# A change to a kernel

A Trainium2 kernel in raw Bass. Each change is traced through the code before it is run; then its result is given, and at the end why.

## The inputs

From the reference program:

~~~python
D_MODEL = 1024
BATCH = 1
SEQ = 1024
DEPTH = 2
DEC_BATCH = 8
DEC_SEQ = 16
PAST_LEN = 512
CHUNK = 64
QBLOCK = 128
EPS = 1e-6
NEG = -1e30
CONV_W = 256
CONV_K = 3
MLA_HEADS = 4
Q_LORA = 256
KV_LORA = 128
QK_NOPE = 128
QK_ROPE = 64
V_HEAD = 128
MLA_W = MLA_HEADS * V_HEAD
MLA_THETA = 10000.0
MLA_SCALE = (QK_NOPE + QK_ROPE) ** -0.5
SWA_HEADS = 4
SWA_KV_HEADS = 2
SWA_G = SWA_HEADS // SWA_KV_HEADS
SWA_HD = 64
SWA_W = SWA_HEADS * SWA_HD
WINDOW = 128
SWA_CACHE = WINDOW - CHUNK
SWA_THETA = 150000.0
D_MIX = CONV_W + MLA_W + SWA_W
IN_SIZES = (CONV_W, CONV_W, CONV_W, CONV_W,
            Q_LORA, KV_LORA, QK_ROPE, MLA_W,
            SWA_HEADS * SWA_HD, SWA_KV_HEADS * SWA_HD, SWA_KV_HEADS * SWA_HD, SWA_W)
D_IN = sum(IN_SIZES)
kernel_name = "hybrid_stream_conv_mla_swasink_step"
_drawn_inputs = setup_inputs
def setup_inputs(seed: int = 0) -> dict:
    key = jax.random.key(seed)
    ks = jax.random.split(key, 21)
    def nrm(k, shape, scale):
        return jax.random.normal(k, shape, jnp.float32) * scale
    return {
        "x_prompt": nrm(ks[0], (BATCH, SEQ, D_MODEL), 1.0),
        "x_sample": nrm(ks[1], (DEC_BATCH, DEC_SEQ, D_MODEL), 1.0),
        "c_prompt": nrm(ks[2], (BATCH, D_MODEL), 1.0),
        "c_sample": nrm(ks[3], (DEC_BATCH, D_MODEL), 1.0),
        "cache_conv": nrm(ks[4], (DEPTH, DEC_BATCH, CONV_K - 1, CONV_W), 1.0),
        "cache_mla_ckv": nrm(ks[5], (DEPTH, DEC_BATCH, PAST_LEN, KV_LORA), 1.0),
        "cache_mla_krope": nrm(ks[6], (DEPTH, DEC_BATCH, PAST_LEN, QK_ROPE), 1.0),
        "cache_swa_k": nrm(ks[7], (DEPTH, DEC_BATCH, SWA_CACHE, SWA_KV_HEADS, SWA_HD), 1.0),
        "cache_swa_v": nrm(ks[8], (DEPTH, DEC_BATCH, SWA_CACHE, SWA_KV_HEADS, SWA_HD), 1.0),
        "norm_g": 1.0 + nrm(ks[9], (DEPTH, D_MODEL), 0.05),
        "w_mod": nrm(ks[10], (DEPTH, D_MODEL, 3 * D_MODEL), D_MODEL ** -0.5),
        "b_mod": nrm(ks[11], (DEPTH, 3 * D_MODEL), 0.01),
        "w_in": nrm(ks[12], (DEPTH, D_MODEL, D_IN), D_MODEL ** -0.5),
        "conv_w": nrm(ks[13], (DEPTH, CONV_K, CONV_W), CONV_K ** -0.5),
        "q_norm_g": 1.0 + nrm(ks[14], (DEPTH, Q_LORA), 0.05),
        "kv_norm_g": 1.0 + nrm(ks[15], (DEPTH, KV_LORA), 0.05),
        "w_uq": nrm(ks[16], (DEPTH, Q_LORA, MLA_HEADS * (QK_NOPE + QK_ROPE)), Q_LORA ** -0.5),
        "w_ukv": nrm(ks[17], (DEPTH, KV_LORA, MLA_HEADS * (QK_NOPE + V_HEAD)), KV_LORA ** -0.5),
        "swa_sink": nrm(ks[18], (DEPTH, SWA_HEADS), 1.0),
        "w_out": nrm(ks[19], (DEPTH, D_MIX, D_MODEL), D_MIX ** -0.5),
        "final_norm_g": 1.0 + nrm(ks[20], (D_MODEL,), 0.05),
    }
def setup_inputs(seed=0):
    import zlib
    import numpy as np
    out = dict(_drawn_inputs(seed))
    spreads = {}
    factors = {'cache_mla_krope': 3.418, 'q_norm_g': 8.0, 'swa_sink': 8.0}
    for name, (base, spread) in spreads.items():
        noise = np.random.default_rng([zlib.crc32(name.encode()), seed]).standard_normal(out[name].shape)
        drawn = base * np.exp(spread * noise) if base else spread * noise
        out[name] = __import__('jax').numpy.asarray(drawn.astype(out[name].dtype))
    for name, factor in factors.items():
        out[name] = (out[name] * factor).astype(out[name].dtype)
    return out
~~~

## The kernel

This version passes the check below. Parts that the changes do not touch are left out, as marked.

~~~python
import numpy as np
import concourse.bass as bass
from concourse import mybir
F32 = mybir.dt.float32
F32R = mybir.dt.float32r
BF16 = mybir.dt.bfloat16
ACT = mybir.ActivationFunctionType
ALU = mybir.AluOpType
AX = mybir.AxisListType
P = 128
D = 1024
KD = D // P
DEPTH = 2
SEQ, NB, TS = 1024, 8, 16
NTOK = SEQ + NB * TS
TILES = NTOK // P
ST = TILES - 1
PAST = 512
BLK = 384
NBLK = NTOK // BLK
# ... lines 21 to 28 left out
KV_KR, Q_LAT, M_G0, M_G1, S_Q, SK_SV, S_G, CV_H, CV_C, CV_B, CV_G = range(11)
PAIRS = [(1280, 192), (1024, 256), (1472, 256), (1728, 256), (1984, 256), (2240, 256), (2496, 256),
# ... lines 31 to 35 left out
T3, B11, B21, T2, T1, T4, B22, B12 = range(8)
# ... lines 37 to 40 left out
NSUM = NIN + 2 * NOUT
# ... lines 42 to 46 left out
ROPED = (2 * KV_KR + 1, 2 * S_Q, 2 * S_Q + 1, 2 * SK_SV)
# ... lines 48 to 110 left out
def side(t):
    return P_ORDER.index(t) % 2
# ... lines 113 to 134 left out
def steps(order, latents, copies):
    jobs, units, rows, tiles = range(NJOBS), range(NUNITS), range(N_GATE + N_SHIFT_SCALE), range(SPLIT_FROM, ST)
# ... lines 137 to 142 left out
    assert not any(todo[what] for what, _ in done), todo
    return done
TENSOR_STEPS = steps(TENSOR_ORDER, range(HEADS * NBLK), ())
SCALAR_STEPS = steps(SCALAR_ORDER, range(0, HEADS * NBLK, 2), [n for n in range(NUNITS) if COPIER[n] == 0])
# ... lines 147 to 153 stand in the diff
    def at(self, layer, k):
        return layer * self.per + k + self.first
class Lane:
    def __init__(self, eng, layer, own=None):
        self.eng, self.layer, self.own, self.count = eng, layer, own, {}
    def link(self, ins, sig=None):
        sig = sig or self.own
# ... lines 161 to 164 left out
def build(nc, io):
    H_AT, X_AT, G_AT, RAW_AT, SPL_AT, TAB_AT, ZT_AT, N_AT, SM_AT = (
        0, 73728, 115200, 152064, 168448, 184832, 194048, 203424, 221856)
    base = -(-nc.sbuf_base // 32) * 32
    def at(name, off, shape, dt=F32):
        return nc.alloc_sbuf_tensor_at(name, shape, dt, offset=base + off)
# ... lines 171 to 178 left out
    krT = at("krT", X_AT + 18432, [P, NTOK])
# ... lines 180 to 216 left out
    tab = at("tab", TAB_AT, [P, 2, NTOK])
    qas = at("qas", ZT_AT + 2048, [P, NB, 64])
    rot = at("rot", ZT_AT, [P, NTOK])
    svT = at("svT", ZT_AT + 4608, [P, NTOK])
# ... lines 221 to 298 left out
    tab_in = sg("rope_table_landed", 16 * 3, 16)
# ... lines 300 to 342 left out
    z_dve = sg("chunk_read_by_vector", NSUM, 1)
    roped = sg("rope_done", 4 + 2 * NBLK)
    halves_in = sg("swapped_rope_halves_landed", 16 * 4 * len(ROPED))
# ... lines 346 to 355 left out
    lat_c = sg("latents_normed", 3)
    q_bc = sg("sample_query_rstds_spread", 1)
    q_ok = sg("sample_queries_normed", 1)
    svt_T = sg("swa_values_turned", 3)
    svt_c = sg("swa_values_copied", 3)
# ... lines 361 to 434 left out
    def b3(t):
        return t.rearrange("p (n t) -> p n t", t=BLK)
# ... lines 437 to 446 left out
    def w_views(c, last, load=None):
        if c >= NIN:
            k = c - NIN
            s = plans[last][1][("out", k // 2) if k < NOUT else ("again", 0)]
            src = raw[:, s[0], :, (c % 2) * P:(c % 2 + 1) * P]
# ... lines 452 to 457 left out
        if pair in (S_Q, S_G):
            g = c % 2
            src = r.rearrange("p k (a g d) -> p k g a d", a=2, g=2)[:, :, g]
# ... lines 461 to 473 left out
    def rope_rows(c):
        return {2 * KV_KR + 1: krT[:], 2 * SK_SV: skT[:]}[c] if c // 2 != S_Q else sqT[:, c % 2, :]
# ... lines 476 to 512 left out
    with nc.Block() as block:
        @block.sync
        def _(sp):
# ... lines 516 to 518 left out
            def load_pair(layer, i, slot):
                c0, w = PAIRS[i]
                src = io["w_in"][layer].rearrange("(k p) n -> p k n", p=P)[:, :, c0:c0 + w]
                for ks in ((slice(4, 8), slice(0, 4)) if i == CV_H else (slice(0, KD),)):
                    sp.dma_start(raw[:, slot, ks, 0:w], src[:, ks]).then_inc(w_in[slot].sem, 16)
# ... lines 524 to 535 left out
            sp.dma_start(tab[:], io["c_rope"][0]).then_inc(tab_in.sem, 16)
            def layer(L, last):
# ... lines 538 to 553 left out
                def load(x):
                    kind, i = x
                    slot = plan[x][0]
                    before = [y for y in [("in", 0), ("in", 1)] + loads[:loads.index(x)] if plan[y][0] == slot][-1]
                    free(before)
                    sem = w_in[slot].sem
                    if kind in ("gate", "next"):
                        lm, col = (L, 2 * D + 256 * i) if kind == "gate" else (L + 1, 256 * i)
                        src = io["w_mod"][lm].rearrange("(k p) n -> p k n", p=P)[:, :, col:col + 256]
                        for ks in ((slice(4, 8), slice(0, 4)) if col == 0 else (slice(0, KD),)):
                            sp.dma_start(raw[:, slot, ks], src[:, ks]).then_inc(sem, 16)
                    elif kind == "in":
                        load_pair(L, i, slot)
                    elif kind == "after":
# ... lines 568 to 572 left out
                    else:
                        cols = slice(256 * i, 256 * i + 256)
                        src = io["w_out"][L, 0:768].rearrange("(k p) n -> p k n", p=P)[:, :, cols]
# ... lines 576 to 579 left out
                        sp.dma_start(raw[:, slot, 0:6, :], src).then_inc(sem, 16)
                def rope_table(which, used):
                    sp.wait_ge(roped.sem, roped.at(lane.layer, used))
                    sp.dma_start(tab[:], io["c_rope"][which]).then_inc(tab_in.sem, 16)
                def swap_halves(c):
                    sp.wait_ge(z_dve.sem, z_dve.at(lane.layer, c + 1))
# ... lines 586 to 592 stand in the diff
                        sp.wait_ge(qa_mm.sem, qa_mm.at(lane.layer, HEADS * NBLK))
                    elif b == 1:
                        sp.wait_ge(outs.sem, outs.at(lane.layer, 16 * N_STORES))
                    else:
# ... lines 597 to 600 left out
                for x_ in loads[:len(PAIRS) - 2]:
# ... lines 602 to 605 left out
                    elif x_ == ("in", M_G1 + 1):
                        sp.wait_ge(z_dve.sem, z_dve.at(lane.layer, 2 * M_G0 + 2))
                        sp.dma_start(mg_kept[:, 0:2], mg[:, 0:2]).then_inc(mg_out[0].sem, 16)
                    elif x_ == ("in", M_G1 + 2):
                        sp.wait_ge(z_dve.sem, z_dve.at(lane.layer, 2 * M_G1 + 2))
                        sp.dma_start(mg_kept[:, 2:4], mg[:, 2:4]).then_inc(mg_out[1].sem, 16)
                    elif x_ == ("in", S_G):
                        swap_halves(2 * S_Q)
                        swap_halves(2 * S_Q + 1)
                    elif x_ == ("in", CV_H):
                        swap_halves(2 * SK_SV)
                        sp.wait_ge(svt_c.sem, svt_c.at(lane.layer, 3))
# ... lines 618 to 622 left out
                for i in range(2):
                    sp.dma_start(sv_s[i][0:CH], io["cache_swa_v"][L, i]).then_inc(sws_in.sem, 16)
                    for j in range(4):
                        b = 4 * i + j
                        sp.dma_start(sv_s[i][CH:OWN_KEYS, j, :], sv[TS * b:TS * b + TS, ST, :]).then_inc(sws_in.sem, 16)
# ... lines 628 to 631 left out
                sp.wait_ge(lat_c.sem, lat_c.at(lane.layer, 3))
                sp.dma_start(io["mla_ckvT"][L], ckvT[:]).then_inc(outs.sem, 16)
                sp.dma_start(io["mla_kropeT"][L], krT[0:64, :]).then_inc(outs.sem, 16)
                sp.dma_start(io["swa_kT"][L], skT[:, SEQ - CH:NTOK]).then_inc(outs.sem, 16)
                sp.dma_start(io["swa_v"][L], sv[:, ST - 1:TILES, :]).then_inc(outs.sem, 16)
                sp.wait_ge(z_dve.sem, z_dve.at(lane.layer, 2 * CV_B + 1))
# ... lines 638 to 671 left out
                for k in range(KD):
                    sp.wait_ge(z_dve.sem, z_dve.at(lane.layer, NIN + k + 1))
# ... lines 674 to 676 left out
                for j, k in enumerate(ORDER_B):
                    sp.wait_ge(z_dve.sem, z_dve.at(lane.layer, NIN + NOUT + j + 1))
                    sp.dma_start(x_kept[:, k, COLS_A:], x[:, k, COLS_A:]).then_inc(x_out_b.sem, 16)
                    if j == 5:
                        load(("after", 1))
                        sp.dma_start(tab[:], io["c_rope"][0]).then_inc(tab_in.sem, 16)
# ... lines 683 to 697 left out
        def _(pool):
# ... lines 699 to 720 left out
            def layer(L, last):
# ... lines 722 to 724 left out
                def weight_sum(p, u):
                    n = UNITS * (p - WHOLE)
                    if u == T3:
                        s, count, _ = unit_view(p, B22, last)
                        pool.wait_ge(w_in[s].sem, w_in[s].at(lane.layer, count))
                        if n:
                            pool.wait_ge(u_used.sem, u_used.at(lane.layer, n - UNITS + T1 + 1))
                        else:
                            pool.wait_ge(z_done.sem, z_done.at(lane.layer, 2 * Q_LAT + 1))
                    elif u == T1:
                        pool.wait_ge(u_used.sem, u_used.at(lane.layer, n + T3 + 1))
                    elif u == T2:
                        if n:
                            pool.wait_ge(u_used.sem, u_used.at(lane.layer, n))
                        else:
                            pool.wait_ge(z_done.sem, z_done.at(lane.layer, 2 * Q_LAT + 2))
                    else:
                        pool.wait_ge(u_used.sem, u_used.at(lane.layer, n + B11 + 1))
                    of = lambda b: unit_view(p, b, last)[2]
                    a, b = {T3: lambda: (of(B22), of(B12)), T1: lambda: (of(B12), of(B11)),
                            T2: lambda: (of(B22), as_unit(p, unit_sum[T1 % RING_SLOTS])),
                            T4: lambda: (of(B21), as_unit(p, unit_sum[T2 % RING_SLOTS]))}[u]()
                    lane.link(pool.tensor_tensor(as_unit(p, unit_sum[u % RING_SLOTS]), a, b, ALU.subtract), w_sum)
                def latent_root(i):
                    pool.wait_ge(lat_mean.sem, lat_mean.at(lane.layer, i + 1))
                    pool.tensor_tensor(rstdl[:, i, :], meanl[:, i, :], mhalf[:], ALU.pow).then_inc(lat_rstd.sem, 1)
                weight_sum(WHOLE, T3)
                for p in range(WHOLE, len(PAIRS)):
# ... lines 753 to 763 stand in the diff
                add_squares(lane, sq_a, 0)
                rstd_a(lane)
                add_squares(lane, sq_b, KD)
# ... lines 767 to 776 left out
        @block.tensor
        def _(pe):
# ... lines 779 to 859 left out
            def layer(L, last):
# ... lines 861 to 877 left out
                def chunk(c, s):
                    pe.wait_ge(lo_w.sem, lo_w.at(lane.layer, c - 1))
                    pe.wait_ge(z_dve.sem, z_dve.at(lane.layer, c - 1))
# ... lines 881 to 892 left out
                def layer_0_in():
                    def tokens(n, q):
                        pe.wait_ge(lo_w.sem, lo_w.at(0, -1))
                        pe.wait_ge(lo_h.sem, FIRST.index((n, q)) + 1)
                        return products(0, [(n, n)], range(2 * q, 2 * q + 2))
                    def keys(n, q):
                        pe.wait_ge(lo_w.sem, lo_w.at(0, 0))
                        pe.wait_ge(lo_h.sem, FIRST.index((n, q)) + 1)
# ... lines 901 to 931 left out
                def first_in():
# ... lines 933 to 947 left out
                    pe.wait_ge(z_dve.sem, z_dve.at(lane.layer, 0))
# ... lines 949 to 953 left out
                def first_out():
                    pe.wait_ge(z_dve.sem, z_dve.at(lane.layer, NIN))
# ... lines 956 to 965 left out
                def out_a(k):
                    pe.wait_ge(lo_w.sem, lo_w.at(lane.layer, NWHOLE + k - 1))
                    pe.wait_ge(z_dve.sem, z_dve.at(lane.layer, NIN + k - 1))
                    s = k % 2
                    products(w_slot(NIN + k), [(n, 3 * s + n) for n in range(2)], range(KD)).then_inc(z_done.sem, 1)
                def out_b(j, spread=False):
# ... lines 972 to 977 left out
                    if j >= 2:
                        pe.wait_ge(z_dve.sem, z_dve.at(lane.layer, NIN + NOUT + j - 1))
# ... lines 980 to 992 left out
                def seven(p, then):
# ... lines 994 to 1006 left out
                    pe.wait_ge(z_dve.sem, z_dve.at(lane.layer, 2 * p - 1))
                    unit(T3)
                    area_products(T3, summed(S3), 1, True, True).then_inc(u_used.sem, 1)
                    then("T3")
                    unit(B11)
                    area_products(B11, plain(0, 0), 0, True, True).then_inc(p1_mm.sem, 1)
                    then("P1")
                    area_products(B11, plain(0, 2), 2, True, False).then_inc(u_used.sem, 1)
# ... lines 1015 to 1019 left out
                    area_products(B21, plain(1, 0), 0, True, True).then_inc(u_used.sem, 1)
                    then("B21")
                    pe.wait_ge(z_dve.sem, z_dve.at(lane.layer, 2 * p))
                    unit(T2)
                    area_products(T2, summed(S2), 4, True, True).then_inc(u_used.sem, 1)
                    then("T2")
                    unit(T1)
                    area_products(T1, summed(S1), 3, True, True).then_inc(u_used.sem, 1)
# ... lines 1028 to 1030 left out
                    area_products(T4, plain(1, 1), 1, True, True).then_inc(u_used.sem, 1)
# ... lines 1032 to 1036 left out
                    area_products(B22, summed(S4), 3, True, True).then_inc(u_used.sem, 1)
                    then("P3")
                    unit(B12)
                    area_products(B12, plain(0, 2), 5, False, True).then_inc(u_used.sem, 1)
                    then("B12")
# ... lines 1042 to 1055 left out
                def squares_turn(n):
# ... lines 1057 to 1062 left out
                    for i in range(4) if n < 2 else (1,):
                        mm = pe.transpose(psum[:, 6 + n % 2, tile(i)], mix[:, 1, tile(4 * n + i if n < 2 else ST)], ident[:])
                    mm.then_inc(qsq_T.sem, 1)
                def turn_latents(n):
# ... lines 1067 to 1070 left out
                    else:
                        pe.wait_ge(lat_c.sem, lat_c.at(lane.layer, 1))
                    for i in range(4 if n < 2 else 1):
                        mm = pe.transpose(psum[:, 6 + n % 2, tile(i)], lat_t[:, 4 * n + i, :], ident[:])
# ... lines 1075 to 1081 stand in the diff
                    if n:
# ... lines 1083 to 1089 stand in the diff
                def with_latents(after):
                    if after == "B11":
                        raw_turn(0)
                    elif after == "B21":
                        raw_turn(1)
                    elif after == "T2":
                        squares_turn(2)
                        raw_turn(2)
                    elif after == "T4":
                        squares_turn(0)
                        squares_turn(1)
                    elif after == "P3":
                        turn_latents(0)
# ... lines 1103 to 1109 stand in the diff
                def local_scores(t):
                    if t:
                        pe.wait_ge(expd_p.sem, expd_p.at(lane.layer, t))
# ... lines 1113 to 1119 stand in the diff
                        for b in range(NB):
                            i, strip = b // 4, slice(32 * (b % 4), 32 * (b % 4) + 32)
                            for kv, half in enumerate(HALVES):
                                mm = pe.matmul(local_s[strip, kv, P * i:P * i + OWN_KEYS],
                                               sq_s[half, b, :], sk_s[half, b, :],
                                               start=True, stop=True)
                    for i in range(2 if t < ST else 0):
                        for a in range(2):
                            first = t * P - CH if t and a == 0 else t * P
                            w = P if t or a else CH
                            q = slice(t * P + CH * a, t * P + CH * a + CH)
                            for kv, half in enumerate(HALVES):
                                to = local_s[HALVES[a], kv, P * i:P * i + P]
                                mm = pe.matmul(to[:, 0:w], sqT[half, i, q], skT[half, first:first + w],
                                               start=True, stop=True)
                                if w < P:
                                    mm = pe.matmul(to[:, w:P], edge[half.start:half.start + 1, 0:CH],
                                                   edge[half.start:half.start + 1, CH:], start=True, stop=True)
                    mm.then_inc(score_p.sem, 1)
                def local_turn(t):
# ... lines 1140 to 1142 left out
                    for h in range(HEADS):
                        w = P if t < ST else OWN_KEYS
# ... lines 1145 to 1147 left out
                def local_weigh(t):
                    pe.wait_ge(copied_p.sem, copied_p.at(lane.layer, t + 1))
                    if t == 1:
                        pe.wait_ge(svh_in.sem, svh_in.at(lane.layer, 64))
                    for b in range(NB if t == ST else 0):
                        i, j = divmod(b, 4)
                        for kv, half in enumerate(HALVES):
                            to = local_v[half, :].rearrange("p (g t) -> p g t", g=2)[:, :, TS * b:TS * b + TS]
                            mm = pe.matmul(to, sv_s[i][0:OWN_KEYS, j, half],
                                           pT_p[t % 2][0:OWN_KEYS, kv, P * i + 32 * j:P * i + 32 * j + 32],
                                           start=True, stop=True)
                    for a in range(2 if t < ST else 0):
                        v = sv_half[(t - 1) // 4][:, (t - 1) % 4, :] if t and a == 0 else sv[:, t, :]
                        q = slice(CH * a, CH * a + CH)
                        for kv, half in enumerate(HALVES):
                            mm = pe.matmul(local_v[half, :].rearrange("p (g t) -> p g t", g=2)[:, :, q], v[:, half],
                                           pT_p[t % 2][:, kv, :].rearrange("p (g t) -> p g t", g=2)[:, :, q],
                                           start=True, stop=True)
                    mm.then_inc(pv_p.sem, 1)
                def turned(n):
                    if n == 1:
                        pe.wait_ge(gated_p.sem, gated_p.at(lane.layer, TILES))
                    elif n == 2:
                        pe.wait_ge(turn_c.sem, turn_c.at(lane.layer, 1))
                    for i in range(4 if n < 2 else 1):
                        mm = pe.transpose(psum[:, 7 - n % 2, tile(i)], ckvT[:, tile(4 * n + i)], ident[:])
                    mm.then_inc(turn_T.sem, 1)
                def query_weights(k):
                    if k == 0:
                        s, count = plan[("ukv", 0)]
                        pe.wait_ge(w_in[s].sem, w_in[s].at(lane.layer, count))
                    pe.wait_ge(turn_c.sem, turn_c.at(lane.layer, 2 + k))
                    for h in range(HEADS):
                        mm = pe.matmul(psum[:, 6 + k, tile(h)], w_uqT[:, h, tile(k)], w_ukT[:, h, :], start=True, stop=True)
# ... lines 1182 to 1207 stand in the diff
                query_weights(0)
                query_weights(1)
                def ring_free(step):
                    what, m = RING[RING.index(step) - 4]
                    if what == "rope":
                        pe.wait_ge(roped.sem, roped.at(lane.layer, 4 + m + 1))
# ... lines 1214 to 1216 left out
                def q_rope(m):
                    n, j = divmod(m, 2)
                    if m == 0:
                        pe.wait_ge(up_lo.sem, up_lo.at(lane.layer, 1))
                        pe.wait_ge(z_dve.sem, z_dve.at(lane.layer, NIN - 1))
                    elif m == 3:
                        pe.wait_ge(z_dve.sem, z_dve.at(lane.layer, NIN))
# ... lines 1224 to 1244 left out
                def ring_read():
                    latent_queries(NBLK)
                    pe.wait_ge(roped.sem, roped.at(lane.layer, 4 + 2 * NBLK))
# ... lines 1248 to 1253 left out
                def scores(j):
# ... lines 1255 to 1258 left out
                    else:
                        pe.wait_ge(roped.sem, roped.at(lane.layer, 4 + 4))
# ... lines 1261 to 1397 left out
        def _(act):
# ... lines 1399 to 1430 left out
            def first_hi(lane, n, q):
                ks = slice(2 * q, 2 * q + 2)
                if (n, q) in BY_VECTOR:
                    act.wait_ge(s_h.sem, BY_VECTOR.index((n, q)) + 1)
# ... lines 1435 to 1447 left out
            def first_split(c):
                _, src, view = w_views(c, False)
# ... lines 1450 to 1492 left out
            def layer(L, last):
# ... lines 1494 to 1504 left out
                def chunk(c):
# ... lines 1506 to 1528 left out
                    elif pair == CV_G:
                        act.wait_ge(z_dve.sem, z_dve.at(lane.layer, 2 * CV_B + 2))
# ... lines 1531 to 1534 left out
                def local_copy(t):
                    act.wait_ge(turned_p.sem, turned_p.at(lane.layer, t + 1))
                    if t >= 2:
                        act.wait_ge(pv_p.sem, pv_p.at(lane.layer, t - 1))
                    w = P if t < ST else OWN_KEYS
                    lane.link(act.activation(pT_p[t % 2][0:w], local_t[0:w], ACT.Copy), copied_p)
                    if t == ST - 1:
                        act.wait_ge(sws_in.sem, sws_in.at(lane.layer, 16 * (3 + NB)))
                        lane.link(act.activation(sk_s[:, :, CH:], skT[:, SEQ:NTOK].rearrange("p (b t) -> p b t", t=TS),
                                                 ACT.Copy))
                        lane.link(act.activation(sq_s[:].rearrange("p b (g t) -> p b g t", g=2),
                                                 sqT[:, :, SEQ:NTOK].rearrange("p g (b t) -> p b g t", t=TS), ACT.Copy), own_k)
# ... lines 1547 to 1556 left out
                def unit_split(p, w):
                    if p == len(PAIRS):
                        return
                    n, s = UNITS * (p - WHOLE), w % RING_SLOTS
                    if w in (T3, T1, T2, T4):
                        act.wait_ge(w_sum.sem, w_sum.at(lane.layer, 4 * (p - WHOLE) + (T3, T1, T2, T4).index(w) + 1))
                        src, to = unit_sum[s][:], unit_hi[s][:]
                    else:
                        slot, count, src = unit_view(p, w, last)
                        to = as_unit(p, unit_hi[s])
                        act.wait_ge(w_in[slot].sem, w_in[slot].at(lane.layer, count))
                        if n + w >= RING_SLOTS:
                            act.wait_ge(u_used.sem, u_used.at(lane.layer, n + w - RING_SLOTS + 1))
                        else:
                            act.wait_ge(z_done.sem, z_done.at(lane.layer, 2 * Q_LAT + (1 if w == B11 else 2)))
                    lane.link(act.activation(to, src, ACT.Copy), u_hi)
# ... lines 1573 to 1578 left out
                def conv_tap_0(j):
                    act.wait_ge(z_dve.sem, z_dve.at(lane.layer, 2 * CV_C + j + 1))
# ... lines 1581 to 1600 left out
                def values_copy(n):
                    w = 4 if n < 2 else 1
                    act.wait_ge(svt_T.sem, svt_T.at(lane.layer, n + 1))
                    lane.link(act.activation(sv[:, 4 * n:4 * n + w, :],
                                             psum[:, 7, 0:P * w].rearrange("p (t c) -> p t c", c=P), ACT.Copy),
                              svt_c)
                def latents_back(n):
                    act.wait_ge(lat_T.sem, lat_T.at(lane.layer, n + 1))
                    cols = slice(4 * P * n, min(4 * P * (n + 1), NTOK))
                    lane.link(act.activation(ckvT[:, cols], psum[:, 6 + n % 2, 0:cols.stop - cols.start], ACT.Copy,
                                             scale=vec[:, V_KVG:V_KVG + 1]), lat_c)
# ... lines 1612 to 1617 left out
                def query_parts():
                    act.wait_ge(score_p.sem, score_p.at(lane.layer, TILES))
                    act.wait_ge(q_ok.sem, q_ok.at(lane.layer, 1))
# ... lines 1621 to 1633 left out
                unit_split(WHOLE, T3)
                unit_split(WHOLE, B11)
                unit_split(WHOLE, B21)
                chunk(3)
                sum_split(S2)
                for p in range(WHOLE, len(PAIRS)):
                    t = 2 * (p - S_G)
                    if p > WHOLE and 2 * p - 1 in ACT_CHUNKS:
# ... lines 1642 to 1664 stand in the diff
                    unit_split(p, B22)
# ... lines 1666 to 1680 stand in the diff
                    unit_split(p + 1, B11)
                    if p == CV_C:
                        conv_tap_0(0)
                    if t == ST:
# ... lines 1685 to 1689 left out
                    unit_split(p + 1, B21)
                    if p == SK_SV:
# ... lines 1692 to 1698 left out
                act.wait_ge(z_dve.sem, z_dve.at(lane.layer, NIN))
                def turn_query(m):
                    act.wait_ge(qr_mm.sem, qr_mm.at(lane.layer, m + 1))
                    act.wait_ge(roped.sem, roped.at(lane.layer, max(4, m + 2)))
# ... lines 1703 to 1737 left out
                def split_keys(m):
                    if m:
                        act.wait_ge(roped.sem, roped.at(lane.layer, 4 + 2 * NBLK))
                    hi, k = ((kr_hi, krT), (ckv_hi, ckvT))[m]
                    lane.link(act.activation(hi[:], k[:], ACT.Copy), key_hi)
                def split_q(t):
# ... lines 1744 to 1748 left out
                    else:
                        act.wait_ge(roped.sem, roped.at(lane.layer, 4 + 2 * NBLK))
                    act.wait_ge(roped.sem, roped.at(lane.layer, 4 + 2 * (t // 3 + 1)))
# ... lines 1752 to 1760 left out
                def out_half(i):
                    n, half = OUT_HALVES[i]
                    if i == 0:
                        act.wait_ge(score.sem, score.at(lane.layer, NJOBS))
                        act.wait_ge(pt_T.sem, pt_T.at(lane.layer, GROUPS[INDEX["p", ST - 2]]["units"][-1] + 1))
# ... lines 1766 to 1806 left out
                for k in range(NOUT):
                    act.wait_ge(z_dve.sem, z_dve.at(lane.layer, NIN + k + 1))
# ... lines 1809 to 1811 left out
                def squares_b(*js):
                    for j in js:
                        act.wait_ge(z_dve.sem, z_dve.at(lane.layer, NIN + NOUT + j + 1))
# ... lines 1815 to 1853 left out
        def _(dve):
# ... lines 1855 to 1943 left out
            def first_lo(n, q):
                ks = slice(2 * q, 2 * q + 2)
                dve.wait_ge(hi_h.sem, FIRST.index((n, q)) + 1)
                before.link(dve.tensor_tensor(h_lo[:, ks, blk(n)], first_tokens(n, ks), h_hi[:, ks, blk(n)].bitcast(F32),
                                              ALU.subtract), lo_h)
            def w_rests(c):
                _, src, view = w_views(c, False)
# ... lines 1951 to 1993 left out
            dve.sem_inc(z_dve.sem, 1)
            def layer(L, last):
# ... lines 1996 to 2001 left out
                cp = lambda *a, sig=None: lane.link(dve.tensor_copy(*a), sig)
                def split_w(c, load=None):
                    _, src, view = w_views(c, last, load)
# ... lines 2005 to 2030 left out
                def local_normalise(t):
                    s = 2 + t % 2
                    dve.wait_ge(expd_p.sem, expd_p.at(lane.layer, t + 1))
                    tt(psum_p[:, s, :], psum_p[:, s, :], esink[:, s, :], ALU.add)
                    lane.link(dve.reciprocal(rinv[:, s, :], psum_p[:, s, :]))
                    w = P if t < ST else OWN_KEYS
                    p = probs_p[t % 2][:, :, 0:w]
                    tt(p, p, spread(rinv[:, s, :], w), ALU.mult, sig=probs_ok_p)
                def local_gate(t):
                    dve.wait_ge(pv_p.sem, pv_p.at(lane.layer, t + 1))
                    dve.wait_ge(score_p.sem, score_p.at(lane.layer, min(t + 2, TILES)))
                    for kv, half in enumerate(HALVES):
                        out = mix[half, 6:8, tile(t)]
                        stt(out, local_v[half, :].rearrange("p (g t) -> p g t", g=2), 0.5, out, ALU.mult, ALU.mult,
                            sig=gated_p if kv else None)
# ... lines 2046 to 2051 left out
                def take(c):
# ... lines 2053 to 2058 left out
                    if c in ACT_CHUNKS:
                        dve.wait_ge(z_act.sem, z_act.at(lane.layer, ACT_CHUNKS.index(c) + 1))
                    if pair == KV_KR and j == 0:
                        cp(b3(ckvT[:]), z, sig=z_dve)
                    elif pair == KV_KR:
                        tt(b3(krT[:]), z, b3(krT[:]), ALU.add, sig=z_dve)
                    elif pair == Q_LAT:
                        ts(b3(cq[:, j, :]), z, vec[:, V_QG + j:V_QG + j + 1], None, ALU.mult, sig=z_dve)
                    elif pair in (M_G0, M_G1):
# ... lines 2068 to 2077 stand in the diff
                    elif pair == CV_H:
                        dve.wait_ge(lat_T.sem, lat_T.at(lane.layer, 3))
                        cp(b3(mix[:, j, :]), z, sig=z_dve)
                    elif pair == CV_C:
# ... lines 2082 to 2086 left out
                        cp(us[:, :, 0:2], convc[:, j, :].rearrange("p (b t) -> p b t", t=2))
# ... lines 2088 to 2090 left out
                        tt(us[:, :, 2:], z[:, 2, SEQ - 2 * BLK:].rearrange("p (b t) -> p b t", t=TS), per_sample(y),
                           ALU.mult, sig=z_dve)
                    elif pair == CV_B:
                        tt(b3(mix[:, j, :]), z, b3(mix[:, j, :]), ALU.mult, sig=z_dve)
                    else:
                        r = (rot, svT)[j]
                        stt(b3(r[:]), b3(r[:]), 1.0, z, ALU.add, ALU.mult, sig=z_dve)
                def work(c):
# ... lines 2099 to 2109 stand in the diff
                                dve.wait_ge(mq_h.sem, mq_h.at(lane.layer, k + 1))
                                tt(mq_lo[:, k], psum[:, 6 + k, :].rearrange("p (h c) -> p h c", h=HEADS),
                                   mq_hi[:, k].bitcast(F32), ALU.subtract, sig=mq_l)
                        stt(mix[:, j, :], (rot, svT)[j][:], 0.5, mix[:, j, :], ALU.mult, ALU.mult, sig=conv_ok if j else None)
                def conv_tap(j, i):
# ... lines 2115 to 2120 left out
                    if i == 2:
                        cp(state[:, j, 0:2], up[:, SEQ:SEQ + 2])
                        cp(state[:, j, 2:].rearrange("p (b t) -> p b t", t=2), us[:, :, TS:TS + 2])
                def token_sums():
                    tt(tok[3][:], tok[2][:], tok[3][:], ALU.add, sig=tok_sum)
                    tt(tok[2][:], tok[0][:], tok[2][:], ALU.subtract, sig=tok_sum)
                    tt(tok[0][:], tok[3][:], tok[0][:], ALU.subtract, sig=tok_sum)
                    tt(tok[1][:], tok[1][:], tok[0][:], ALU.subtract, sig=tok_sum)
                def sum_rest(i):
                    dve.wait_ge(tok_hi.sem, tok_hi.at(lane.layer, i + 1))
                    hi = toksum_hi[i][:] if i < 2 else (h_hi if i == S2 else h_lo)[:, 0:4, blk(1)]
                    tt(toksum_lo[i][:], tok[(2, 3, 0, 1)[i]][:], hi.bitcast(F32), ALU.subtract, sig=tok_lo)
                def unit_rest(p, w):
                    if p == len(PAIRS):
                        return
                    n, s = UNITS * (p - WHOLE), w % RING_SLOTS
                    dve.wait_ge(u_hi.sem, u_hi.at(lane.layer, n + w + 1))
                    if w == T1:
                        dve.wait_ge(w_sum.sem, w_sum.at(lane.layer, 4 * (p - WHOLE) + 3))
                    elif w == T2:
                        dve.wait_ge(w_sum.sem, w_sum.at(lane.layer, 4 * (p - WHOLE) + 4))
                    if w in (T3, T1, T2, T4):
                        tt(unit_lo[s][:], unit_sum[s][:], unit_hi[s][:].bitcast(F32), ALU.subtract, sig=u_lo)
                    else:
                        tt(as_unit(p, unit_lo[s]), unit_view(p, w, last)[2], as_unit(p, unit_hi[s]).bitcast(F32), ALU.subtract,
                           sig=u_lo)
# ... lines 2147 to 2182 left out
                def query_norm():
                    dve.wait_ge(lat_rstd.sem, lat_rstd.at(lane.layer, 2))
                    for a, sign in enumerate((1, -1)):
                        ts(q_scale[:, a, :], rstdl[:, 1, :], sign * MLA_SCALE, None, ALU.mult)
                    dve.wait_ge(q_bc.sem, q_bc.at(lane.layer, 1))
                    tt(cq[:, :, SEQ:NTOK], cq[:, :, SEQ:NTOK], psum[:, 7, 0:P].unsqueeze(1).broadcast_to([P, 2, P]),
                       ALU.mult, sig=q_ok)
                def query_parts():
                    dve.wait_ge(up_hi.sem, up_hi.at(lane.layer, 1))
                    tt(cq_lo[:], cq[:], cq_hi[:].bitcast(F32), ALU.subtract)
                    tt(w_uqr_lo[:], w_uqr[:], w_uqr_hi[:].bitcast(F32), ALU.subtract, sig=up_lo)
# ... lines 2194 to 2196 left out
                take(0)
                split_w(2)
                split_w(3)
                take(1)
                token_sums()
                work(1)
                take(2)
                sum_rest(S3)
                sum_rest(S1)
                unit_rest(WHOLE, T3)
                unit_rest(WHOLE, B11)
                unit_rest(WHOLE, B21)
                take(3)
# ... lines 2210 to 2234 stand in the diff
                    whole_0(p)
                    if p == CV_C + 1:
                        conv_tap(0, 2)
                    if t >= 2:
                        local_normalise(t)
                    share_6(p)
                    unit_rest(p, B22)
# ... lines 2242 to 2245 left out
                    if p == SK_SV:
# ... lines 2247 to 2249 left out
                    if t == 0:
                        local_normalise(0)
                    unit_rest(p, B12)
# ... lines 2253 to 2276 stand in the diff
                work(NIN - 1)
                dve.wait_ge(tab_in.sem, tab_in.at(lane.layer, 32))
                def rope_query(m):
                    n, j = divmod(m, 2)
                    dve.wait_ge(qr_rot.sem, qr_rot.at(lane.layer, m + 1))
                    rope(qr[:, j, blk(n)], psum[:, rope_bank(m), 0:BLK], tab[:, 0, blk(n)], tab[:, 1, blk(n)], rot[:, blk(m % 3)],
                         roped)
                def latent_query(m):
                    n, h = divmod(m, HEADS)
                    dve.wait_ge(qa_mm.sem, qa_mm.at(lane.layer, m + 1))
                    cp(qa[:, h, blk(n)], psum[:, latent_bank(m), 0:BLK], sig=qa_v)
                def sample_queries():
# ... lines 2289 to 2295 left out
                    for a in range(2):
                        cp(qas[:, :, 32 * a:32 * a + 32].rearrange("p b (j t) -> p b j t", j=2),
# ... lines 2298 to 2432 left out
                if last:
# ... lines 2434 to 2449 left out
                    after = Lane(dve, DEPTH)
# ... lines 2451 to 2494 left out
def kernel(**inputs):
# ... lines 2496 to 2527 left out
    for name, a in named.items():
        arrays[f"in_{name}"] = a
        io[name] = nc.dram_tensor(f"in_{name}", a.shape, mybir.dt.from_np(a.dtype), kind="ExternalInput").ap()
    for name, shape in _OUTS:
        io[name] = nc.dram_tensor(f"out_{name}", shape, F32, kind="ExternalOutput").ap()
# ... lines 2533 to 2544 left out
~~~

## The check

Each version is built for the chip and then run in the instruction-level simulator with its race detector on. The run must end, and the outputs must be finite and agree with the reference within bounds. A version can fail by a data race, a semaphore race, a deadlock, NaN or inf, wrong values, a read of memory that it has not written, or a refusal by the build. The simulator fills memory that was never written with NaN and refuses most reads of bytes that still belong to an earlier tile.

## Change 1, to the kernel above

~~~diff
--- before.py
+++ after.py
@@ -147,7 +147,7 @@
 VECTOR_STEPS = steps(VECTOR_ORDER, range(1, HEADS * NBLK, 2), [n for n in range(NUNITS) if COPIER[n] == 1])
 N_STORES = 5
 Y_ENDS = 8
-DVE_STEPS, ACT_STEPS = 259, 48
+DVE_STEPS, ACT_STEPS = 256, 48
 class Signal:
     def __init__(self, nc, name, per, first=0):
         self.sem, self.per, self.name, self.first = nc.alloc_semaphore(name), per, name, first
@@ -586,7 +586,8 @@
                     if ROPED.index(c):
                         sp.wait_ge(roped.sem, roped.at(lane.layer, ROPED.index(c)))
                     for a, b in QUADS:
-                        sp.dma_start(rot[a:a + 32, :], rope_rows(c)[b:b + 32, :]).then_inc(halves_in.sem, 16)
+                        src = svT if ROPED.index(c) else krT
+                        sp.dma_start(rot[a:a + 32, :], src[b:b + 32, :]).then_inc(halves_in.sem, 16)
                 def cache(b):
                     s = b % 2
                     if b == 0:
@@ -753,11 +754,11 @@
                     weight_sum(p, T1)
                     weight_sum(p, T2)
                     weight_sum(p, T4)
+                    if p + 1 < len(PAIRS):
+                        weight_sum(p + 1, T3)
                     if p == WHOLE:
                         pool.wait_ge(z_act.sem, z_act.at(lane.layer, Q_SQUARED))
                         pool.tensor_tensor(mix[:, 1, :], mix[:, 1, :], mix[:, 7, :], ALU.add).then_inc(lat_acc.sem, 1)
-                    if p + 1 < len(PAIRS):
-                        weight_sum(p + 1, T3)
                     if p == SK_SV:
                         for i in range(2):
                             latent_root(i)
@@ -1075,7 +1076,7 @@
                     mm.then_inc(lat_T.sem, 1)
                 def sample_query_spread():
                     pe.wait_ge(lat_rstd.sem, lat_rstd.at(lane.layer, 2))
-                    pe.wait_ge(lat_c.sem, lat_c.at(lane.layer, 2))
+                    pe.wait_ge(svt_c.sem, svt_c.at(lane.layer, 3))
                     pe.matmul(psum[:, 7, 0:P], rstdl[:, 1, ST:TILES].broadcast_to([P, P]), ident[:], start=True, stop=True)\
                         .then_inc(q_bc.sem, 1)
                 def turn_values(n):
@@ -1083,7 +1084,7 @@
                         pe.wait_ge(svt_c.sem, svt_c.at(lane.layer, n))
                     else:
                         pe.wait_ge(z_dve.sem, z_dve.at(lane.layer, 2 * SK_SV + 2))
-                        pe.wait_ge(q_ok.sem, q_ok.at(lane.layer, 1))
+                        pe.wait_ge(lat_c.sem, lat_c.at(lane.layer, 2))
                     for i in range(4 if n < 2 else 1):
                         mm = pe.transpose(psum[:, 7, tile(i)], svT[:, tile(4 * n + i)], ident[:])
                     mm.then_inc(svt_T.sem, 1)
@@ -1103,7 +1104,6 @@
                         turn_latents(1)
                     elif after == "B12":
                         turn_latents(2)
-                        sample_query_spread()
                 for p in range(WHOLE, SK_SV):
                     seven(p, lambda after: None)
                 seven(SK_SV, with_latents)
@@ -1113,7 +1113,7 @@
                     else:
                         pe.wait_ge(roped.sem, roped.at(lane.layer, 4))
                         pe.wait_ge(lat_c.sem, lat_c.at(lane.layer, 3))
-                        pe.wait_ge(svt_c.sem, svt_c.at(lane.layer, 3))
+                        pe.wait_ge(q_ok.sem, q_ok.at(lane.layer, 1))
                     if t == ST:
                         pe.wait_ge(sws_in.sem, sws_in.at(lane.layer, 16 * (3 + NB)))
                         pe.wait_ge(own_k.sem, own_k.at(lane.layer, 1))
@@ -1182,26 +1182,26 @@
                     mm.then_inc(mq_mm.sem, 1)
                 def with_local(t):
                     def then(after):
-                        if t == 0 and after in ("B11", "block 2", "B21"):
-                            turn_values(("B11", "block 2", "B21").index(after))
+                        if t == 0 and after in ("T3", "P1", "B11"):
+                            turn_values(("T3", "P1", "B11").index(after))
+                        elif t == 0 and after == "block 2":
+                            sample_query_spread()
                         elif t == 0 and after == "T2":
                             local_scores(0)
-                        elif after == ("T4" if t else "B22"):
+                        elif after == ("B22" if t == 0 else "T1" if t == ST else "T4"):
                             local_turn(t)
-                        elif t and after == ("P1" if t > 2 else "B11"):
+                        elif t and after == ("B11" if t > 2 else "block 2"):
                             local_turn(t - 1)
-                        elif t and after == "block 2":
+                        elif t and after == ("block 2" if t > 2 else "B21"):
                             local_weigh(t - 1)
                             local_scores(t)
-                        elif after == "P3":
+                        elif after == "P3" and t < ST:
                             local_weigh(t)
-                            if t < ST:
-                                local_scores(t + 1)
-                            else:
-                                turned(0)
-                        elif after == "B12" and t == ST:
-                            turned(1)
-                            turned(2)
+                            local_scores(t + 1)
+                        elif after == "T4":
+                            local_weigh(ST)
+                        elif t == ST and after in ("B22", "P3", "B12"):
+                            turned(("B22", "P3", "B12").index(after))
                     return then
                 for p in range(S_G, len(PAIRS)):
                     seven(p, with_local(2 * (p - S_G)))
@@ -1642,23 +1642,24 @@
                         chunk(2 * p - 1)
                     if p == S_G:
                         latents_back(2)
+                        values_copy(0)
                     first_product(p)
+                    if p == S_G:
+                        values_copy(1)
                     if p == CV_C + 1:
                         conv_tap_0(1)
+                    unit_split(p, T2)
+                    if p == S_G:
+                        values_copy(2)
                     if t >= 4:
                         local_copy(t - 1)
-                    unit_split(p, T2)
-                    if t == 2:
-                        local_copy(1)
                     unit_split(p, T1)
                     if p == SK_SV:
                         latent_copies(0)
-                    elif p == S_G:
-                        values_copy(0)
                     unit_split(p, T4)
-                    if p == S_G:
-                        values_copy(1)
-                    elif t >= 2:
+                    if t == 2:
+                        local_copy(1)
+                    if t >= 2:
                         local_exps(t)
                     if p == SK_SV:
                         latent_copies(1)
@@ -1666,15 +1667,14 @@
                     if p == WHOLE:
                         sum_split(S4)
                     if p == S_G:
-                        values_copy(2)
                         local_exps(0)
                     unit_split(p, B12)
                     if p == SK_SV:
                         latent_copies(2)
+                    if t >= 0:
+                        local_copy(t)
                     if t == ST:
                         query_parts()
-                    if t >= 0:
-                        local_copy(t)
                     unit_split(p + 1, T3)
                     if 2 * p in ACT_CHUNKS:
                         chunk(2 * p)
@@ -2068,10 +2068,15 @@
                         m = b3(mg_at(pair, j))
                         stt(m, m, 1.0, z, ALU.add, ALU.mult, sig=z_dve)
                     elif pair == SK_SV and j == 1:
+                        dve.wait_ge(halves_in.sem, halves_in.at(lane.layer, 64 * len(ROPED)))
                         cp(b3(svT[:]), z, sig=z_dve)
                     elif pair in (SK_SV, S_Q):
+                        n = ROPED.index(c)
                         dve.wait_ge(mg_out[pair == SK_SV].sem, mg_out[pair == SK_SV].at(lane.layer, 16))
-                        cp(b3(rope_rows(c)), z, sig=z_dve)
+                        dve.wait_ge(tab_in.sem, tab_in.at(lane.layer, 16))
+                        dve.wait_ge(halves_in.sem, halves_in.at(lane.layer, 64 * n))
+                        tt(b3(rope_rows(c)), z, b3(tab[:, 0, :]), ALU.mult)
+                        tt(b3(svT[:]), z, b3(tab[:, 1, :]), ALU.mult, sig=z_dve)
                     elif pair == S_G:
                         g = b3(mix[:, 6 + j, :])
                         stt(g, g, 1.0, z, ALU.add, ALU.mult, sig=z_dve)
@@ -2099,11 +2104,12 @@
                     pair, j = divmod(c, 2)
                     if c in ROPED:
                         out, n = rope_rows(c), ROPED.index(c)
-                        dve.wait_ge(tab_in.sem, tab_in.at(lane.layer, 16 if n else 0))
                         dve.wait_ge(halves_in.sem, halves_in.at(lane.layer, 64 * (n + 1)))
-                        tt(out, out, tab[:, 0, :], ALU.mult)
-                        tt(rot[:], rot[:], tab[:, 1, :], ALU.mult)
-                        tt(out, out, rot[:], ALU.add, sig=roped)
+                        if n == 0:
+                            dve.wait_ge(tab_in.sem, tab_in.at(lane.layer, 0))
+                            tt(out, out, tab[:, 0, :], ALU.mult)
+                            tt(rot[:], rot[:], tab[:, 1, :], ALU.mult)
+                        tt(out, out, rot[:], ALU.subtract if n else ALU.add, sig=roped)
                     elif pair == CV_G:
                         if j:
                             for k in range(2):
@@ -2210,25 +2216,26 @@
                 sum_rest(S2)
                 for p in range(WHOLE, len(PAIRS)):
                     t = 2 * (p - S_G)
-                    if t >= 2:
-                        local_normalise(t - 1)
                     if p == CV_B + 1:
                         conv_tap(1, 2)
+                    if p == S_Q + 1:
+                        work(2 * S_Q)
                     if p > WHOLE:
                         take(2 * p - 1)
-                        if p == SK_SV + 1:
-                            work(2 * SK_SV)
-                            query_norm()
                         if p == S_G + 1:
                             local_gate(0)
                     share_7(p)
                     if p == CV_C + 1:
                         conv_tap(0, 1)
+                    if p == SK_SV + 1:
+                        work(2 * SK_SV)
                     unit_rest(p, T2)
-                    if p == S_Q + 1:
-                        work(2 * S_Q)
                     unit_rest(p, T1)
                     unit_rest(p, T4)
+                    if p == S_Q + 1:
+                        work(2 * S_Q + 1)
+                    if p == SK_SV + 1:
+                        query_norm()
                     if t >= 2:
                         local_gate(t - 1)
                         local_maxima(t)
@@ -2253,24 +2260,25 @@
                     if p == SK_SV:
                         latent_mean()
                     whole_1(p)
-                    if p == S_Q + 1:
-                        work(2 * S_Q + 1)
                     if t == ST:
+                        local_gate(t)
                         query_parts()
-                    take(2 * p)
-                    unit_rest(p + 1, T3)
                     if p == SK_SV:
                         latent_norm()
                         query_mean()
+                    unit_rest(p + 1, T3)
+                    take(2 * p)
                     whole_3(p)
-                    if t >= 2:
+                    if 2 <= t < ST:
                         local_gate(t)
                     if 0 <= t < ST:
                         local_maxima(t + 1)
                     unit_rest(p + 1, B11)
+                    if 0 <= t < ST:
+                        local_normalise(t + 1)
+                    unit_rest(p + 1, B21)
                     if p == CV_B:
                         conv_tap(1, 1)
-                    unit_rest(p + 1, B21)
                     if p > CV_B:
                         work(2 * p)
                 take(NIN - 1)
~~~

### Trace

1. Hunks in order.
   - DVE_STEPS goes 259→256.
   - sync `swap_halves`: the source is `svT` for the last three of ROPED.
   - pool: `weight_sum(p + 1, T3)` goes ahead of the add on `mix[:, 1]`.
   - tensor: `sample_query_spread` waits `svt_c` 3; `turn_values(0)` waits `lat_c` 2; the spread call leaves B12 of SK_SV; `local_scores(0)` waits `q_ok`.
   - tensor `with_local`: new hook table (bank 7, the local score, turn and weigh products, `turned`).
   - scalar: `values_copy`, `local_copy` and `query_parts` are reordered.
   - vector `take`: waits on `halves_in` and `tab_in`, products into `rope_rows` and `svT`.
   - vector `work`: shorter for n>0, with a subtract.
   - vector loop: `work`, `query_norm`, `local_normalise`, `local_gate`, `take` and others move.

2. Does 256 match? The old `work` had two unsignalled tt per roped chunk, 4·2 = 8 own steps. The new code has 2 for n=0 and one in `take`, `tt(b3(rope_rows(c)), z, b3(tab[:, 0, :]), ALU.mult)`, for each of three chunks: 5. 8−5 = 3 and 259−3 = 256. The moved calls keep their number. The constant agrees.

3. Is the rope value preserved? With ROPED = (1, 8, 9, 10), the old result is x·t0 + swap(x)·t1. The new `svT` holds x·t1, the DMA swaps it, and `work` subtracts swap(x)·swap(t1). These are equal if t1 changes sign between the halves, as a signed sine table does. The table and QUADS are left out, so this stays unproven, though plausible. The operands are legal: one PSUM input `z` and one SBUF table each.

4. Can `svT` be overwritten while a swap reads it? Chunk 8 waits 64·1, chunk 9 waits 64·2, chunk 10 waits 64·3, and chunk 11 waits `64 * len(ROPED)` = 256. Swap c is issued only after `z_dve` c+1, so at each wait nothing beyond the awaited swaps is in flight, and no later DMA can fill the count early. `rot` is guarded by `roped.at(lane.layer, ROPED.index(c))`. The bytes at ZT_AT+4608 may have other names in omitted lines, and nothing is claimed of them.

5. Can the earlier `work(8)` stall? At p=5 it precedes `take(9)`. Swap 8 needs `z_dve` 9, given by `take(8)` at p=4, and follows the load of ("in", S_G). In the printed code neither needs `take(9)`. Swap 9 needs `z_dve` 10 and `roped` 2, both given before `work(9)`, which stands after T4. Swap 10 needs `z_dve` 11 and `roped` 3, both given in p=5, so `take(11)` in p=6 gets its 256. That chain moves.

6. Pool at WHOLE: `weight_sum(3, T3)` does not need `lat_acc`, and the add still precedes the p=3 trip. The squares turn comes at SK_SV. Harmless.

7. Tensor, p=6, t=0, the first hooks.
   - T3: `turn_values(0)` waits `z_dve` 12 and `lat_c` 2. Bank 7 held `turn_latents(1)`, and `lat_c` 2 says it was copied.
   - P1: `turn_values(1)` waits `svt_c` 1, given by `values_copy(0)`, which stands before `first_product(p)`.
   - B11: `turn_values(2)` waits `svt_c` 2, given after `first_product`, which the P1 product allows.
   - "block 2": the spread waits `svt_c` 3, from `values_copy(2)` after `unit_split(6, T2)`. That split needs pool's T1 and T2 sums, which need `u_used` only through T3 of this pair. All are reachable.

8. Next hook, T2: `local_scores(0)` waits `q_ok` 1. Vector reaches `query_norm` after `unit_rest(6, T4)`. Scalar's split of T4 needs `w_sum` 4, and pool's T4 needs `u_used` n+B11+1, that is n+2, which the tensor queue has already passed. `q_bc` was given at block 2. So `q_ok` arrives and the tensor queue goes on through T1.

9. Next hook: t=0 with after = "T4". Does anything match? Running the chain by hand:
   - in ("T3", "P1", "B11"): no.
   - "block 2": no. "T2": no.
   - `after == ("B22" if t == 0 else "T1" if t == ST else "T4")`: compared with "B22", no.
   - `elif t and after == ("B11" if t > 2 else "block 2")`: t is 0, so false.
   - `elif t and after == ("block 2" if t > 2 else "B21")`: false.
   - `elif after == "P3" and t < ST`: no.
   - `elif after == "T4": local_weigh(ST)`: true, since this arm has no test of t.
   
   For t = 2, 4 and 6 the earlier arm takes T4 as `local_turn(t)`. For t = 8 the earlier arm takes T1 and this arm is intended. Only t=0 falls through by mistake.

10. Is the hook really called with "T4"? The call itself is in omitted lines after `area_products(T4, ...)`, but `with_latents` does its squares turns under `after == "T4"`, and the old table turned probabilities there for t>0. `seven` takes the same path for every p, so the call happens at p=6 too.

11. What does `local_weigh(8)` do there? Its first line is `pe.wait_ge(copied_p.sem, copied_p.at(lane.layer, t + 1))`, which in layer 0 asks for nine copies. `copied_p` is raised by scalar's `local_copy`, whose first call `local_copy(0)` waits `turned_p` 1. That comes from `local_turn(0)` at the B22 hook, behind the blocked wait on the same in-order tensor queue. The count is 0 and cannot rise. Scalar stops at `local_copy(0)`, if not sooner for the B22 product. The other engines then run out of tensor results. The cycle is independent of timing.

12. Other hooks, briefly. t=2: block 2 turns tile 1, B21 weighs 1 and scores 2, T4 turns 2, P3 weighs 2 and scores 3. t=4: B11, block 2, T4 and P3 in the same pattern. t=8: T1 turns 8, T4 weighs 8, and B22, P3 and B12 do `turned(0..2)`. The new `local_normalise(t + 1)` needs an exp whose call is in omitted lines; nothing is concluded there.

13. Weighing: the unguarded T4 arm stops the tensor queue in the first layer at pair S_G on every schedule. The rope rewrite and the earlier use of `svT` have ordering waits in the printed lines, and their doubts are only possible. No certain fault precedes the hang. The forecast is that the run never ends: tensor waits for nine copies while scalar waits for the first turn.

Verdict before the run: it deadlocks (chance of passing: 3 in 100).

### Result

The version deadlocked.

~~~text
DeadlockException: Deadlock detected!
simulate(): machine quiescent with 43 timeline(s) still parked — deadlock:
  core 0 I-11041: parked on SemWait { wait: SyncWait { sync_type: semaphore, id: 140, ant_name: Some("weight_unit_hi_ready"), wait_mode: sem_ge_imm, wait_value: Some(41), wait_reg: None }, receive_overhead_ns: 7 }
  core 0 I-2164: parked on SemWait { wait: SyncWait { sync_type: semaphore, id: 204, ant_name: Some("prompt_local_turned_copied"), wait_mode: sem_ge_imm, wait_value: Some(9), wait_reg: None }, receive_overhead_ns: 29 }
[cut]
~~~

## Trying a fix

Steps 9 and 11 found this fault. The wait for 9 on `prompt_local_turned_copied` is `local_weigh(ST)` run at t=0. The wait for 41 on `weight_unit_hi_ready` is likely vector's `unit_rest(7, T3)`, behind scalar's blocked `local_copy(0)`. The T4 arm needs the test `t == ST`.

~~~diff
--- before.py
+++ after.py
@@ -1199,5 +1199,5 @@
                             local_weigh(t)
                             local_scores(t + 1)
-                        elif after == "T4":
+                        elif t == ST and after == "T4":
                             local_weigh(ST)
                         elif t == ST and after in ("B22", "P3", "B12"):
~~~

At t=0 the T4 hook now does nothing, so the tensor queue reaches B22 and turns tile 0. At t=8 scalar can split B22 and B12 and copy tile 8 before T4's weighing needs it. No count changes. The remaining risk is a hidden second fault: the signed table behind the new subtract, left-out bank waits in the later pairs, or `whole_1` ahead of `local_gate(8)`. The printed waits make a pass more likely than not. Chance of passing: 80 in 100.

The patched version passed the check.

The run confirms that the one added test ends the deadlock and that no second fault stood behind it in the simulator; the patched version was not run on a chip. It cures the fault: `local_weigh(ST)` stays at T4 of the last pair and is gone at t=0, with no order added and nothing of the change given up. The printed table shows no other arm to mend. That vector's `unit_rest(7, T3)` made the wait for 41 was a guess, marked likely, resting partly on left-out definitions.

## Why change 1 failed

The rule comes from the code: a wait cannot be met by an increment that depends on later work of the same in-order queue. Before the change, the only T4 arm was `("T4" if t else "B22")`, so T4 did nothing at t=0 and `local_weigh(ST)` could not be reached there. The hang page of the Trainium skill names unsatisfiable semaphore waits as a cause of hangs, so a chip would hang too (not run).

The trace in hindsight. Steps 9 to 11 decided it. Step 8 is false in one count: "needs `w_sum` 4"; for p=6 the code gives 4·(6−2)+4 = 20, with WHOLE taken as 2. The conclusion stands.

Step 10's call and step 7's `first_product` order rested on left-out lines; the message bears both out, since the run reached the wait for 9. Step 3's sign doubt, step 4's doubt over other names for the `svT` bytes and step 12's open `local_normalise(t + 1)` are settled for the simulator: the patched version passes with all three in place.

To carry over. When a hook table that dispatches on both loop step and hook name is rewritten, run every hook name at the first, middle and last step, and check that an arm meant for the last step tests for it. For any extra call found, compare its wait count with what earlier work on that queue can have released.
